# A change to a kernel

A Trainium2 kernel in raw Bass. Each change is traced through the code before it is run; then its result is given, and at the end why.

## The inputs

From the reference program:

~~~python
D_MODEL = 1024
BATCH = 1
SEQ = 256
DEPTH = 2
GRID_W = 64
CTX_LEN = 256
N_MOD = 6
NORM_EPS = 1e-6
NEG_INF = -1e30
ROPE_BASE = 10000.0
Q_BLOCK = 128
A_HEAD_DIM = 64
A_HEADS = D_MODEL // (2 * A_HEAD_DIM)
A_WIDTH = A_HEADS * A_HEAD_DIM
WIN_ROWS_MAX = 8
WIN_COLS = 16
B_WIDTH = D_MODEL // 2
B_CONV = 31
C_WIDTH = D_MODEL // 2
C_CONV = 3
D_QK_DIM = 64
D_V_DIM = 2 * D_QK_DIM
D_HEADS = D_MODEL // (4 * D_QK_DIM)
D_QK_COLS = D_HEADS * 2 * D_QK_DIM
D_WIDTH = D_HEADS * D_V_DIM
EVEN_IN = 3 * A_WIDTH + 2 * B_WIDTH
EVEN_OUT = A_WIDTH + B_WIDTH
ODD_IN = 3 * C_WIDTH + 2 * D_QK_COLS + D_WIDTH
ODD_OUT = C_WIDTH + D_WIDTH
N_GROUPS = 4
EXPERTS_PER_GROUP = 8
N_EXPERTS = N_GROUPS * EXPERTS_PER_GROUP
TOP_K = 2
D_EXPERT = D_MODEL // 4
N_EVEN = (DEPTH + 1) // 2
N_ODD = DEPTH // 2
kernel_name = "hybrid_natten_conformer_shortconv_diffattn_hmoe_dit"
_drawn_inputs = setup_inputs
def setup_inputs(seed: int = 0) -> dict:
    key = jax.random.key(seed)
    ks = iter(jax.random.split(key, 32))
    def nrm(shape, scale):
        return jax.random.normal(next(ks), shape, jnp.float32) * scale
    return {
        "x": nrm((BATCH, SEQ, D_MODEL), 1.0),
        "c": nrm((BATCH, D_MODEL), 1.0),
        "ctx": nrm((BATCH, CTX_LEN, D_MODEL), 1.0),
        "c_ctx": nrm((D_MODEL,), 1.0),
        "w_mod": nrm((DEPTH, D_MODEL, N_MOD * D_MODEL), D_MODEL ** -0.5),
        "b_mod": nrm((DEPTH, N_MOD * D_MODEL), 0.02),
        "norm_mix": 1.0 + nrm((DEPTH, D_MODEL), 0.05),
        "norm_ffn": 1.0 + nrm((DEPTH, D_MODEL), 0.05),
        "norm_final": 1.0 + nrm((D_MODEL,), 0.05),
        "even_w_in": nrm((N_EVEN, D_MODEL, EVEN_IN), D_MODEL ** -0.5),
        "even_w_out": nrm((N_EVEN, EVEN_OUT, D_MODEL), EVEN_OUT ** -0.5),
        "even_rpb": nrm((N_EVEN, A_HEADS, 2 * WIN_ROWS_MAX - 1, 2 * WIN_COLS - 1), 0.02),
        "even_dw": nrm((N_EVEN, B_CONV, B_WIDTH), B_CONV ** -0.5),
        "even_dw_b": nrm((N_EVEN, B_WIDTH), 0.01),
        "even_ln_g": 1.0 + nrm((N_EVEN, B_WIDTH), 0.05),
        "even_ln_b": nrm((N_EVEN, B_WIDTH), 0.01),
        "odd_w_in": nrm((N_ODD, D_MODEL, ODD_IN), D_MODEL ** -0.5),
        "odd_w_out": nrm((N_ODD, ODD_OUT, D_MODEL), ODD_OUT ** -0.5),
        "odd_conv": nrm((N_ODD, C_CONV, C_WIDTH), C_CONV ** -0.5),
        "odd_lambda": nrm((N_ODD, 4, D_QK_DIM), 0.1),
        "odd_subln": 1.0 + nrm((N_ODD, D_V_DIM), 0.05),
        "moe_wg": nrm((DEPTH, D_MODEL, N_GROUPS), D_MODEL ** -0.5),
        "moe_bg": nrm((DEPTH, N_GROUPS), 0.01),
        "moe_we": nrm((DEPTH, D_MODEL, N_EXPERTS), D_MODEL ** -0.5),
        "moe_be": nrm((DEPTH, N_EXPERTS), 0.01),
        "moe_w1": nrm((DEPTH, N_EXPERTS, D_MODEL, D_EXPERT), D_MODEL ** -0.5),
        "moe_w3": nrm((DEPTH, N_EXPERTS, D_MODEL, D_EXPERT), D_MODEL ** -0.5),
        "moe_w2": nrm((DEPTH, N_EXPERTS, D_EXPERT, D_MODEL), D_EXPERT ** -0.5),
    }
def setup_inputs(seed=0):
    import zlib
    import numpy as np
    out = dict(_drawn_inputs(seed))
    spreads = {}
    factors = {'even_rpb': 3.094, 'odd_subln': 2.754}
    for name, (base, spread) in spreads.items():
        noise = np.random.default_rng([zlib.crc32(name.encode()), seed]).standard_normal(out[name].shape)
        drawn = base * np.exp(spread * noise) if base else spread * noise
        out[name] = jnp.asarray(drawn.astype(out[name].dtype))
    for name, factor in factors.items():
        out[name] = (out[name] * factor).astype(out[name].dtype)
    return out
~~~

## The kernel

This version passes the check below. Parts that the changes do not touch are left out, as marked.

~~~python
from contextlib import ExitStack
import numpy as np
import concourse.bass as bass
from concourse import mybir
F32 = mybir.dt.float32
I32 = mybir.dt.int32
F16 = mybir.dt.float16
ALU = mybir.AluOpType
ACT = mybir.ActivationFunctionType
AX = mybir.AxisListType
P = 128
D = 1024
SEQ = 256
# ... lines 14 to 19 left out
NEG = -1e30
# ... lines 21 to 23 left out
PAD = TAPS // 2
# ... lines 25 to 28 left out
EXPERTS = GROUPS * PER_GROUP
BLK = 256
RING = 12
SLOT = NCH * BLK
PER_LOOP = 4
CAP = 64
NBLK = TOK // CAP
SKIP = 2048
MOD_PER_LAYER = 6
BANKS = 8
C_ID, C_SWAP, C_TRI, C_ONE, C_REV, C_IOTA, C_VAL, C_POW, C_OFF = 0, 128, 256, 384, 512, 640, 704, 720, 752
# ... lines 40 to 42 left out
def constants():
# ... lines 44 to 65 left out
    axis, half, f = (i % 64) // 32, (i % 32) // 16, i % 16
# ... lines 67 to 82 left out
def psum_plan():
# ... lines 84 to 88 left out
        for (t, h), bank in LATE_BANKS.items():
# ... lines 90 to 204 left out
    for n, (name, who, wide) in enumerate(jobs):
        if placed[name] is None:
            at += at % wide
            banks = [(at + k) % BANKS for k in range(wide)]
            at += wide
        else:
            banks = [placed[name]]
        drained[who] += 1
        plan[name] = dict(n=n, bank=banks[0], wide=wide, full=n + 1, who=who, drained=drained[who],
# ... lines 214 to 229 left out
    return at
SPARE = {0: {(1, 2): 3, (2, 2): 0, (4, 2): 4, (5, 2): 1, (7, 2): 2, (8, 2): 5},
         1: {(1, 2): 6, (3, 2): 4, (4, 2): 0, (6, 2): 1, (7, 2): 3, (9, 2): 2, (11, 0): 5}}
# ... lines 233 to 240 stand in the diff
        yield from ((e, 0), (e, 1))
        if e:
            yield e - 1, 2
    yield EXPERTS - 1, 2
IN_RING = {l: [w for w in order_of_use() if w not in SPARE[l]] for l in (0, 1)}
# ... lines 246 to 250 left out
def trunk(nc, A):
# ... lines 252 to 254 left out
    with ctx:
        def sb(name, shape, dt=F32):
            return ctx.enter_context(nc.sbuf_tensor(name, shape, dt))
        def sem(name):
            return ctx.enter_context(nc.semaphore(name))
        X = sb("X", [P, 4, D])
        ring = sb("ring", [P, RING, SLOT])
        RH = sb("RH", [P, 4096])
        RT = sb("RT", [P, 4096])
        RAB = sb("RAB", [P, 4096])
        G = sb("G", [P, 2, D])
        mod_rows = sb("mod_rows", [P, MOD_PER_LAYER + 2, BLK])
        modrow, grow = mod_rows[:, 0:MOD_PER_LAYER, :], mod_rows[:, MOD_PER_LAYER:, :]
        const = sb("const", [P, C_END])
        csilu = sb("csilu", [P, NCH, 32])
        zero_one = sb("zero_one", [P, 2, P], F16)
        craw = sb("craw", [P, 2, NCH])
        WR = sb("WR", [P, NCH, 64])
        RB = sb("RB", [P, GROUPS + EXPERTS])
        RM = sb("RM", [P, 2288])
        BIASF = sb("BIAS", [P, SLOT])
# ... lines 276 to 282 stand in the diff
        ps = ctx.enter_context(nc.psum_tensor("ps", [P, BANKS, 512], F32))
        ident = const[:, C_ID:C_ID + P]
        swap = const[:, C_SWAP:C_SWAP + P]
        reverse = const[:, C_REV:C_REV + P]
        ones = const[:, C_ONE:C_ONE + P]
        iota = const[:, C_IOTA:C_IOTA + CAP]
# ... lines 289 to 298 left out
        PROBS = [PR[:, :, :], G[:, 0, :].rearrange("p (h k) -> p h k", h=2), G[:, 1, :].rearrange("p (h k) -> p h k", h=2)]
# ... lines 300 to 304 left out
        Y = RAB[:, 2048:4096].rearrange("p (c t) -> p c t", c=4)
        DP = RAB[:, 2048:4096].rearrange("p (n k) -> p n k", n=4)
        Z = RM[:, :].rearrange("p (c s t) -> p c s t", c=4, s=2)
# ... lines 308 to 312 left out
        BIAS = BIASF[:, 0:1536].rearrange("p (h j k) -> p h j k", h=4, j=6)
        LAMROW, LAM_JUNK = BIASF[:, 1536:1792], BIASF[:, 1792:1920].rearrange("p (i n) -> p i n", i=2)
        COS, SIN = BIASF[:, 0:SEQ], BIASF[:, SEQ:2 * SEQ]
        GY = PR[:, 0, :]
# ... lines 317 to 321 left out
        back = [RAB[:, 0:2048], RAB[:, 2048:4096], RH[:, 2048:4096], RM[:, 0:2048]]
        XG = RH[:, 0:2048].rearrange("p (b d) -> p b d", b=4)
        YS = RH[:, 2048:3072].rearrange("p (b d) -> p b d", b=2)
        XGX, YSX = RH[:, 3072:3584], RH[:, 3584:4096]
        XT = RT[:, 0:1024].rearrange("p (b j a s) -> p b j a s", b=2, j=4, a=2)
        XTX = RT[:, 1024:1536].rearrange("p (j a s) -> p j a s", j=4, a=2)
        SA = RT[0:CAP, 1536:2048].rearrange("p (b f) -> p b f", b=2)
        HID = RT[0:CAP, 2048:2560].rearrange("p (b f) -> p b f", b=2)
# ... lines 330 to 338 stand in the diff
        sumsq = small[:, 0:20].rearrange("p (k t) -> p k t", k=5)
        root = small[:, 20:40].rearrange("p (k t) -> p k t", k=5)
# ... lines 341 to 348 stand in the diff
        rsum = small[:, 112:116]
        lam = small[:, 116:124]
        subln = small[:, 124:125]
        sublns = small[:, 125:126]
        dss = small[:, 128:136]
        droot = small[:, 136:144]
        drstd = small[:, 144:152]
        topw = small[:, 152:160].rearrange("p (t k) -> p t k", t=4)
# ... lines 357 to 369 left out
        choices, ranked = temp(272, 2, 4, EXPERTS), temp(528, 2, 4, EXPERTS)
# ... lines 371 to 421 left out
        gidx_ready, sidx_ready = sem("gidx_ready"), sem("sidx_ready")
        gathered = [sem(f"gathered{i}") for i in range(4)]
        scattered = [sem(f"scattered{i}") for i in range(2)]
# ... lines 425 to 427 left out
        y_full, y_ready = sem("y_full"), sem("y_ready")
        x_gidx, x_gathered, x_scattered = sem("x_gidx"), sem("x_gathered"), sem("x_scattered")
        x_xT_full, x_xT_ready = sem("x_xT_full"), sem("x_xT_ready")
        x_up_full, x_gate_ready, x_hid_ready = sem("x_up_full"), sem("x_gate_ready"), sem("x_hid_ready")
# ... lines 432 to 437 stand in the diff
        y_scaled = sem("y_scaled")
        stored = sem("stored")
        lam_sums, lam_exp, lam_ready = sem("lam_sums"), sem("lam_exp"), sem("lam_ready")
# ... lines 441 to 448 left out
        tokens = [P * tiles_of[l] for l in (0, 1)]
        hrow = [nc.dram_tensor(f"hrow{l}", [2 * tokens[l], 512], F32).ap() for l in (0, 1)]
        gate_row = {(l, v): nc.dram_tensor(f"gate_row{l}{v}", [2, D], F32).ap() for l in (0, 1) for v in (2, 5)}
        pair_out = [nc.dram_tensor(f"pair_out{l}", [4 * tokens[l], 512], F32).ap() for l in (0, 1)]
# ... lines 453 to 478 left out
        def load_result_gate(eng):
            for half in (0, 1):
                eng.dma_start(GY[CAP * half:CAP * (half + 1), :],
                              gate_row[1, 5][0:1, 512 * half:512 * (half + 1)].broadcast_to([CAP, 512])).then_inc(ld_gate[1, 5], 16)
        def load_gate(eng, l, v):
            streams = (LATENT, CONTEXT)[:2 - l]
            eng.wait_ge(gate_stored[l, v], 16 * len(streams))
            for s in streams:
                eng.dma_start(G[:, s, :], gate_row[l, v][s:s + 1, :].broadcast_to([P, D])).then_inc(ld_gate[l, v], 16)
# ... lines 488 to 507 left out
        def router_weights(eng, l):
# ... lines 509 to 514 left out
            eng.dma_start(RB[:, 0:GROUPS], A["moe_bg"][l:l + 1, :].broadcast_to([P, GROUPS])).then_inc(ld_router[l], 16)
            eng.dma_start(RB[:, GROUPS:], A["moe_be"][l:l + 1, :].broadcast_to([P, EXPERTS])).then_inc(ld_router[l], 16)
        def gate_loaded(eng, l, v):
            eng.wait_ge(ld_gate[l, v], 16 * (2 - l))
        def chained(eng, semaphore):
            count = [0]
            def step(ins, wait=True):
                count[0] += 1
                ins.then_inc(semaphore, 1)
# ... lines 524 to 529 left out
        def _(sp):
# ... lines 531 to 557 left out
            def experts(l):
                base = at[f"moe{l}"]
                assert slots_filled[0] == base
                def weight(slot, landing, i, q, k):
                    e = i * PER_LOOP + q
                    one = slice(e, e + 1) if isinstance(e, int) else bass.ds(e, 1)
# ... lines 564 to 581 left out
                ahead = iter(IN_RING[l])
# ... lines 583 to 705 left out
        def _(pe):
            order = iter(plan)
            used = [0]
# ... lines 709 to 713 left out
            def close(mm):
                mm.then_inc(psum_full, 1)
# ... lines 716 to 718 left out
            def freed(mm):
                if free_due[0]:
                    mm.then_inc(ring_free, free_due[0])
                    free_due[0] = 0
# ... lines 723 to 874 left out
            def experts(l):
                n0, base = EXPERTS * l, at[f"moe{l}"]
# ... lines 877 to 879 left out
                def T(i, q, start=False):
                    n, b = i * PER_LOOP + (n0 + q), q % 2
                    pe.wait_ge(gathered[q % 4], (i + ((n0 + q) // 4 + 1)) * 16)
# ... lines 883 to 899 left out
                def U(i, q, start=False):
# ... lines 901 to 905 left out
                    up(w, lambda c: XT[:, b, c % 4, c // 4, :], ps[:, 2 + b, :]).then_inc(up_full, 1)
# ... lines 907 to 922 left out
                def Dn(i, q):
                    n, b = i * PER_LOOP + (n0 + q), q % 2
                    pe.wait_ge(hidT_ready, n + 1)
                    w = weight(i, q, 2)
                    down(w, lambda f: HT[:, q % 4, f, :], ps[:, 5 + b, :]).then_inc(y_full, 1)
# ... lines 928 to 935 left out
                def more(i, q, count):
                    w = [weight(i, q, k, wait=False) for k in (0, 1)]
                    bank = ps[:, 7, :]
                    with pe.If(count > 0):
                        with pe.Fori(0, count):
                            pe.wait_ge(x_y_ready, pe.snap(extras))
                            pe.reg_add(extras, extras, 1)
                            x = pe.snap(extras)
                            pe.wait_ge(x_gathered, x * 16)
                            for j in range(4):
                                mm = pe.transpose(bank[:, P * j:P * (j + 1)], XGX[:, j:512:4], ident)
                            mm.then_inc(x_xT_full, 1)
                            pe.wait_ge(x_xT_ready, x)
                            up(w, lambda c: XTX[:, c % 4, c // 4, :], bank).then_inc(x_up_full, 1)
                            pe.wait_ge(x_hid_ready, x)
                            pe.sem_inc(pe_passed, 1)
                            for f in (0, 1):
                                mm = pe.transpose(bank[:, CAP * f:CAP * (f + 1)], HIDX[:, f:BLK:2],
                                                  ident[0:CAP, 0:CAP])
                            mm.then_inc(x_hidT_full, 1)
                            pe.wait_ge(x_hidT_ready, x)
                            down(weight(i, q, 2), lambda f: HTX[:, f, :], bank).then_inc(x_y_full, 1)
                def used(i, q, ks):
                    free(sum(not isinstance(i, int) or (PER_LOOP * i + q, k) not in SPARE[l] for k in ks))
                def step(i, q, count, ahead=True):
                    if ahead:
                        T(*job_after(i, q, 1))
# ... lines 963 to 998 stand in the diff
                U(0, 0, start=(l == 0))
                emptied(1)
                T(0, 1, start=(l == 0))
# ... lines 1002 to 1005 left out
                more(0, 0, c[0])
                used(0, 0, (0, 1))
# ... lines 1008 to 1013 left out
                with pe.Fori(PEELED, LAST_GROUP) as i:
                    c = extra_counts(pe, l, i)
                    for q in range(PER_LOOP):
# ... lines 1017 to 1028 stand in the diff
            pe.wait_ge(ld_const, 16)
            for t in NORM_ORDER[0]:
                transpose_tile(0, t)
# ... lines 1032 to 1163 left out
            banks = {(t, h): open_bank("out", 0, t, h) for t in (3, 2) for h in (0, 1)}
# ... lines 1165 to 1188 left out
            def stream_T(s):
                banks = [open_bank("xT", s, i) for i in range(4)]
# ... lines 1191 to 1275 left out
            banks = {(t, h): bank_of(("out", 1, t, h)) for t in (1, 0) for h in (0, 1)}
# ... lines 1277 to 1308 left out
        def _(act):
            step = chained(act, act_step)
            def drain(out, bank, func=ACT.Copy, **kw):
# ... lines 1312 to 1318 left out
            for s in (LATENT, CONTEXT):
                act.dma_start(modrow[s:P:32, :, :],
                              A["b_mod"][0].rearrange("(v j n) -> j v n", j=4, n=BLK)).then_inc(ld_bmod, 16)
                for k, name in enumerate(("norm_mix", "norm_ffn")):
                    act.dma_start(grow[s:P:32, k, :], A[name][0].rearrange("(j n) -> j n", n=BLK)).then_inc(ld_bmod, 16)
# ... lines 1324 to 1328 left out
            def first_norm_tile(t):
                act.wait_ge(ld_x if t < 2 else ld_ctx, 16)
                step(act.activation(H[:, t, :], X[:, t, :], ACT.Square, accum_out=sumsq[:, 0, t:t + 1]))
                act.activation(root[:, 0, t:t + 1], sumsq[:, 0, t:t + 1], ACT.Sqrt,
                               scale=1.0 / D, bias=eps).then_inc(norm_root, 1)
            def squares_of(l, t, h, after=False):
# ... lines 1335 to 1343 left out
                else:
                    act.activation(root[:, k, t:t + 1], part[:, 1:2], ACT.Sqrt,
                                   scale=1.0 / D, bias=part[:, 2:3]).then_inc(norm_root, 1)
            def combine_pair(l, first):
                units = [(t, h) for t in TILE_ORDER[tiles_of[l]][first:first + 2] for h in (0, 1)]
                if first:
                    for t, h in units:
                        y = back[t][:, D * h:D * h + 512]
                        act.wait_ge(y_back[t][h], 16)
                        act.activation(y, y, ACT.Identity, scale=topw[:, t, 0:1]).then_inc(y_scaled, 1)
                for t, h in units:
                    squares_of(l, t, h, after=True)
            def stream_T(s):
                for i in (1, 3):
                    bank = full(act, "xT", s, i)
                    for r in (0, 1):
                        ins = act.activation(hT[:, 2 * i + r, SEQ * s:SEQ * (s + 1)], bank[:, SEQ * r:SEQ * (r + 1)], ACT.Identity,
                                             scale=cols[:, 2, 1, r, i, s:s + 1], bias=cols[:, 2, 0, r, i, s:s + 1])
                    ins.then_inc(act_drained, 1)
# ... lines 1363 to 1368 left out
            def modulated(l, t):
# ... lines 1370 to 1373 left out
                for j in range(4):
                    c = 4 + j
                    ins = act.activation(hT[:, c, P * t:P * (t + 1)], bank[:, P * j:P * (j + 1)], ACT.Identity,
                                         scale=cols[:, k, 1, c % 2, c // 2, s:s + 1], bias=cols[:, k, 0, c % 2, c // 2, s:s + 1])
                ins.then_inc(act_drained, 1)
# ... lines 1379 to 1403 left out
            def experts(l):
                n0 = EXPERTS * l
                def copy_xT(i, q):
                    n, b = i * PER_LOOP + (n0 + q), q % 2
                    act.wait_ge(xT_full, n + 1)
                    act.activation(XT[:, b, :, :, :].rearrange("p j a s -> p (j a s)"), ps[:, b, :],
                                   ACT.Copy).then_inc(xT_ready, 1)
                def silu(i, q):
                    n, b = i * PER_LOOP + (n0 + q), q % 2
                    act.wait_ge(up_full, n + 1)
                    act.activation(SA[:, b, :], ps[0:CAP, 2 + b, 0:BLK], ACT.Silu).then_inc(gate_ready, 1)
# ... lines 1415 to 1427 stand in the diff
                        with act.Fori(0, count):
                            act.reg_add(extras, extras, 1)
                            x = act.snap(extras)
                            act.wait_ge(x_xT_full, x)
                            act.activation(XTX.rearrange("p j a s -> p (j a s)"), bank, ACT.Copy).then_inc(x_xT_ready, 1)
                            act.wait_ge(x_up_full, x)
                            act.activation(SAX, bank[0:CAP, 0:BLK], ACT.Silu).then_inc(x_gate_ready, 1)
                            if l == 0:
                                act.wait_ge(x_y_full, x)
                                act.activation(YSX, bank, ACT.Copy).then_inc(x_y_ready, 1)
                def one(i, q, count, ahead=True):
                    if ahead:
                        copy_xT(*job_after(i, q, 1))
                    silu(i, q)
                    more(q, count)
                    if l == 0:
                        copy_y(i, q - 1)
                copy_xT(0, 0)
                silu(0, 0)
                copy_xT(0, 1)
                act.wait_ge(extra_ready, l + 1)
                c = extra_counts(act, l, 0)
                more(0, c[0])
                for q in range(1, PER_LOOP):
                    one(0, q, c[q])
                with act.Fori(1, LAST_GROUP) as i:
                    c = extra_counts(act, l, i)
                    for q in range(PER_LOOP):
# ... lines 1456 to 1466 stand in the diff
                first_norm_tile(t)
            act.wait_ge(ld_c, 64)
            act.activation(csilu[:, :, 0:2], craw[:, :, :].rearrange("p s c -> p c s"), ACT.Silu).then_inc(c_silu, 1)
# ... lines 1470 to 1489 left out
            for f in (0, 1):
                bank = full(act, "u", 0, f)
                for s in (LATENT, CONTEXT):
                    ins = act.activation(Z[:, f, s, PAD:PAD + SEQ], bank[:, SEQ * s:SEQ * (s + 1)], ACT.Identity,
                                         bias=first_shift[:, 2 * f + s:2 * f + s + 1])
                ins.then_inc(act_drained, 1)
            def exps(n):
# ... lines 1497 to 1499 left out
                for hh in (0, 1):
                    ins = act.activation(PROBS[n % 3][:, hh, keys], bank[:, hh, keys], ACT.Exp, bias=nmax[:, 2 * n + hh:2 * n + hh + 1],
                                         accum_out=sums[:, 2 * (n % 4) + hh:2 * (n % 4) + hh + 1])
                ins.then_inc(act_drained, 1)
# ... lines 1504 to 1580 left out
            def diff_exps(n):
                act.wait_ge(max_ready, UNITS + n + 1)
                for m in (0, 1):
                    drain(DP[:, 2 * (n % 2) + m, :], ps[:, plan["DS", n, m]["bank"], :], ACT.Exp,
# ... lines 1585 to 1633 left out
        def _(dve):
# ... lines 1635 to 1642 left out
            def modulation(l, v):
# ... lines 1644 to 1649 left out
                if v in (1, 4):
                    drained(dve, "mod", l, v)
                    dve.scalar_tensor_tensor(out=modrow[:, v, :], in0=modrow[:, v, :], scalar=1.0,
                                             in1=grow[:, v // 4, :], op0=ALU.add, op1=ALU.mult).then_inc(row_scale, 1)
# ... lines 1654 to 1669 left out
            def modulated(l, t):
# ... lines 1671 to 1674 left out
                for c in range(4):
                    ins = dve.tensor_scalar(hT[:, c, P * t:P * (t + 1)], bank[:, P * c:P * (c + 1)],
# ... lines 1677 to 1739 left out
            def route(l):
# ... lines 1741 to 1746 left out
                for k in (0, 1):
                    step(dve.tensor_tensor(rows_of[:, k * T:(k + 1) * T, :, :],
                                           choices[:, k, 0:T, :].unsqueeze(2).broadcast_to([P, T, 2, EXPERTS]),
                                           const[:, C_VAL + 8 * k:C_VAL + 8 * k + 2 * T].rearrange("p (t v) -> p t v", v=2)
                                           .unsqueeze(3).broadcast_to([P, T, 2, EXPERTS]), ALU.mult), wait=False)
                bank = full(dve, "rank", l)
                step(dve.tensor_tensor(ranked[:, :, 0:T, :], choices[:, :, 0:T, :],
                                       bank[:, 0:EXPERTS * T].rearrange("p (t e) -> p t e", t=T).unsqueeze(1)
                                       .broadcast_to([P, 2, T, EXPERTS]), ALU.mult), wait=False)
# ... lines 1756 to 1760 left out
                def hot(j):
# ... lines 1762 to 1764 left out
                    dve.scalar_tensor_tensor(
# ... lines 1766 to 1768 left out
                        op1=ALU.is_equal).then_inc(slot_hot, 1)
# ... lines 1770 to 1786 left out
                step(dve.tensor_scalar(idx[:, 1:n_blocks, 0, :], later[:, :, 0, :], const[:, C_OFF:C_OFF + 1], None, ALU.add), wait=False)
                step(dve.tensor_scalar(idx[:, 0, 1, :], bank[:, 0:EXPERTS], const[:, C_OFF + 1:C_OFF + 2], None, ALU.add), wait=False)
                done(dve.tensor_scalar(idx[:, 1:n_blocks, 1, :], later[:, :, 1, :], const[:, C_OFF + 1:C_OFF + 2], None, ALU.add))
# ... lines 1790 to 1793 left out
                step(dve.tensor_reduce(gsum[:, 0:T], rexp[:, 0:T, :], AX.X, ALU.add))
                step(dve.scalar_tensor_tensor(out=gsum[:, 0:T], in0=rexp[:, 4, 0:T], scalar=1.0, in1=gsum[:, 0:T],
                                              op0=ALU.add, op1=ALU.mult))
# ... lines 1797 to 1803 stand in the diff
                                       .rearrange("p (k t) -> p k t", k=2)[:, :, 0:2].unsqueeze(3).broadcast_to(of_token), ALU.mult))
                dve.tensor_tensor(late_of, late_by_choice[:, :, 0, :, :], late_by_choice[:, :, 1, :, :], ALU.add).then_inc(routed, 1)
            extras = dve.alloc_register("dve_extras")
            dve.reg_mov(extras, 0)
            def experts(l):
                n0 = EXPERTS * l
                def hidden(i, q):
                    n, b = i * PER_LOOP + (n0 + q), q % 2
                    dve.wait_ge(gate_ready, n + 1)
                    dve.tensor_tensor(HID[:, b, :], SA[:, b, :], ps[CAP:P, 2 + b, 0:BLK], ALU.mult).then_inc(hid_ready, 1)
                def copy_hT(i, q):
                    n, b = i * PER_LOOP + (n0 + q), q % 2
                    dve.wait_ge(hidT_full, n + 1)
                    dve.tensor_copy(HT[:, q % 4, :, ::-1], ps[:, 4, P * b:P * (b + 1)]
                                    .rearrange("p (f s) -> p f s", f=2)).then_inc(hidT_ready, 1)
                def more(q, count):
                    bank = ps[:, 7, :]
                    with dve.If(count > 0):
                        with dve.Fori(0, count):
                            dve.reg_add(extras, extras, 1)
                            x = dve.snap(extras)
                            dve.wait_ge(x_gate_ready, x)
                            dve.tensor_tensor(HIDX, SAX, bank[CAP:P, 0:BLK], ALU.mult).then_inc(x_hid_ready, 1)
                            dve.wait_ge(x_hidT_full, x)
                            dve.tensor_copy(HTX.rearrange("p f s -> p (f s)"), bank[:, 0:P]).then_inc(x_hidT_ready, 1)
                            if l == 1:
                                dve.wait_ge(x_y_full, x)
                                dve.tensor_tensor(YSX, bank, GY, ALU.mult).then_inc(x_y_ready, 1)
# ... lines 1832 to 1850 stand in the diff
                    more(q, count)
                    if l == 1:
                        gated_y(i, q - 1)
                if l == 1:
                    dve.wait_ge(ld_gate[1, 5], 32)
                hidden(0, 0)
                dve.wait_ge(extra_ready, l + 1)
                c = extra_counts(dve, l, 0)
                more(0, c[0])
                for q in range(1, PER_LOOP):
                    one(0, q, c[q])
                with dve.Fori(1, LAST_GROUP) as i:
                    c = extra_counts(dve, l, i)
# ... lines 1864 to 1875 stand in the diff
                        for h in (0, 1):
                            half = slice(512 * h, 512 * (h + 1))
                            dve.wait_ge(y_back[t][h], 32)
                            step(dve.scalar_tensor_tensor(out=X[:, t, half], in0=back[t][:, D * h + 512:D * (h + 1)],
                                                          scalar=topw[:, t, 1:2], in1=X[:, t, half],
                                                          op0=ALU.mult, op1=ALU.add))
                    for h in (0, 1):
                        half = slice(512 * h, 512 * (h + 1))
# ... lines 1884 to 1888 left out
                        dve.wait_ge(y_back[t][h], 16)
# ... lines 1890 to 1905 left out
            def stream_T(s):
                for i in (0, 2):
                    bank = full(dve, "xT", s, i)
                    for r in (0, 1):
                        ins = dve.tensor_scalar(hT[:, 2 * i + r, SEQ * s:SEQ * (s + 1)], bank[:, SEQ * r:SEQ * (r + 1)],
# ... lines 1911 to 1958 left out
            def maxima(n):
# ... lines 1960 to 1969 left out
                dve.tensor_scalar(nmax[:, 2 * n:2 * n + 2], small[:, 96:98], -1.0, None, ALU.mult).then_inc(max_ready, 1)
# ... lines 1971 to 1991 left out
            for ct in range(4):
                ins = dve.scalar_tensor_tensor(out=Y[:, ct, :], in0=bank, scalar=-1.0 / 512, in1=Y[:, ct, :],
                                               op0=ALU.mult, op1=ALU.add)
                ins.then_inc(centred, 1)
# ... lines 1996 to 2021 left out
            normed_tile(1, 1)
            norm_and_logits(0, (3, 2))
# ... lines 2024 to 2029 stand in the diff
            context_pair()
            for t in (3, 2):
# ... lines 2032 to 2039 left out
            def diff_maxima(n):
                banks = [full(dve, "DS", n, m) for m in (0, 1)]
                for m in (0, 1):
                    step(dve.tensor_reduce((m1, m2)[m], banks[m], AX.X, ALU.max), wait=False)
                step.sync()
                dve.tensor_scalar(nmax[:, 2 * n:2 * n + 2], small[:, 96:98], -1.0, None, ALU.mult).then_inc(max_ready, 1)
# ... lines 2046 to 2120 left out
        def _(pool):
# ... lines 2122 to 2124 left out
            pool.memset(grow[:, :, :], 0.0).then_inc(zeroed, 1)
            pool.memset(RM[:, :], 0.0).then_inc(z_clear, 1)
            def mask(h):
                pool.wait_ge(ld_bias[h % 4], 32 * (h // 4 + 1))
                for half in (0, 1):
# ... lines 2130 to 2133 left out
                    ins = pool.affine_select(out=hi, in_=hi, compare_op=ALU.is_ge, fill=NEG, base=54,
# ... lines 2135 to 2137 left out
                    else:
                        ins.then_inc(bias_ready, 1)
# ... lines 2140 to 2142 left out
            def experts(l):
                n0 = EXPERTS * l
                pool.wait_ge(h_stored, 16 * (4 if l == 0 else 6))
                drained(pool, "slots", l, 0)
                def first_gather(q):
                    pool.indirect_dma_start(out=XG[:, q, :], out_offset=None, in_=hrow[l],
                                            in_offset=bass.IndirectOffsetOnAxis(ap=idx[:, 0, 0, q:q + 1], axis=0),
                                            bounds_check=2 * tokens[l] - 1, oob_is_err=False).then_inc(gathered[q], 16)
                def gather(i, q):
# ... lines 2152 to 2154 left out
                    col = idx[:, 0, 0, e:e + 1] if isinstance(e, int) else idx[:, 0, 0, bass.ds(e, 1)]
# ... lines 2156 to 2158 left out
                    pool.indirect_dma_start(out=XG[:, q % 4, :], out_offset=None, in_=hrow[l],
                                            in_offset=bass.IndirectOffsetOnAxis(ap=GIDX[q % 4], axis=0),
                                            bounds_check=2 * tokens[l] - 1, oob_is_err=False).then_inc(gathered[q % 4], 16)
                def scatter(i, q):
                    n, b = i * PER_LOOP + (n0 + q), q % 2
                    pool.wait_ge(y_ready, n + 1)
# ... lines 2165 to 2175 stand in the diff
                        pool.indirect_dma_start(out=pair_out[l],
                                                out_offset=bass.IndirectOffsetOnAxis(ap=idx[:, 0, 1, e:e + 1], axis=0),
                                                in_=YS[:, 1, :], in_offset=None, bounds_check=4 * tokens[l] - 1,
                                                oob_is_err=False).then_inc(late_zeroed, 16)
# ... lines 2180 to 2182 left out
                def fetch(e, k):
# ... lines 2184 to 2190 left out
                    pool.indirect_dma_start(out=XGX, out_offset=None, in_=hrow[l],
                                            in_offset=bass.IndirectOffsetOnAxis(ap=GIDXX, axis=0),
                                            bounds_check=2 * tokens[l] - 1, oob_is_err=False).then_inc(x_gathered, 16)
                def finish():
# ... lines 2195 to 2198 left out
                    pool.indirect_dma_start(out=pair_out[l],
                                            out_offset=bass.IndirectOffsetOnAxis(ap=SIDXX, axis=0),
                                            in_=YSX, in_offset=None, bounds_check=4 * tokens[l] - 1,
                                            oob_is_err=False).then_inc(x_scattered, 16)
                def ahead(i, q, count):
                    with pool.If(count > 0):
                        fetch(i * PER_LOOP + q, 0)
                def more(i, q, count):
                    with pool.If(count > 0):
                        with pool.If(count > 1):
                            with pool.Fori(0, count - 1) as k:
                                finish()
                                fetch(i * PER_LOOP + q, k + 1)
                        finish()
                def one(i, q, counts, first=False):
                    more(i, q, counts[q])
                    if q + 1 < PER_LOOP:
                        ahead(i, q + 1, counts[q + 1])
                    else:
                        ahead(i + 1, 0, extra_counts(pool, l, i + 1)[0])
                    gather(i + 1, q)
                    if not first:
                        scatter(i, q - 1)
# ... lines 2222 to 2227 left out
                for q in range(PER_LOOP):
                    one(0, q, counts, first=(q == 0))
                with pool.Fori(1, LAST_GROUP) as i:
                    counts = extra_counts(pool, l, i)
                    for q in range(PER_LOOP):
                        one(i, q, counts)
                counts = extra_counts(pool, l, LAST_GROUP)
                for q in range(PER_LOOP):
# ... lines 2236 to 2256 stand in the diff
                    ct = 2 * b + f
                    drained(pool, "g", b, f)
                    z = Z[:, ct, :, PAD:PAD + SEQ]
# ... lines 2260 to 2282 left out
~~~

## The check

Each version is built for the chip and then run in the instruction-level simulator with its race detector on. The run must end, and the outputs must be finite and agree with the reference within bounds. A version can fail by a data race, a semaphore race, a deadlock, NaN or inf, wrong values, a read of memory that it has not written, or a refusal by the build. The simulator fills memory that was never written with NaN and refuses most reads of bytes that still belong to an earlier tile.

## Change 1, to the kernel above

~~~diff
--- before.py
+++ after.py
@@ -233,8 +233,9 @@
 MOE_SLOTS = [3 * EXPERTS - len(SPARE[l]) for l in (0, 1)]
 LAST_GROUP = EXPERTS // PER_LOOP - 1
 PEELED = 3
-LATE = (EXPERTS - 2, EXPERTS - 1)
+LATE = (EXPERTS - 3, EXPERTS - 2, EXPERTS - 1)
 LATE_TILES = (1, 0)
+SCATTERED = [sum(e % 2 == b for e in range(LATE[0])) for b in (0, 1)]
 LATE_BANKS = {(1, 0): 0, (1, 1): 1, (0, 0): 2, (0, 1): 4}
 def order_of_use():
     for e in range(EXPERTS):
@@ -276,7 +277,7 @@
         PR = sb("PR", [P, 2, 512])
         chan = sb("chan", [P, 4, 40])
         cols = sb("cols", [P, 4, 2, 2, 4, 2])
-        small = sb("small", [P, 216])
+        small = sb("small", [P, 228])
         idx = sb("idx", [P, NBLK, 2, EXPERTS], I32)
         sidx = sb("sidx_all", [P, 24], I32)
         extra_i = sb("extra_i", [1, 2, EXPERTS // PER_LOOP], I32)
@@ -330,9 +331,10 @@
         SAX, HIDX = RT[0:CAP, 2560:2816], RT[0:CAP, 2816:3072]
         HT = RT[:, 3456:3968].rearrange("p (b f s) -> p b f s", b=4, f=2)
         HTX = RT[:, 3328:3456].rearrange("p (f s) -> p f s", f=2)
-        late_hot = BIASF[:, 512:1024].rearrange("p (t e n) -> p t e n", t=2, e=2)
-        late_T = BIASF[:, 1024:1536].rearrange("p (t e n) -> p t e n", t=2, e=2)
-        first_weight = BIASF[:, 1536:1792].rearrange("p (t n) -> p t n", t=2)
+        late_hot = BIASF[:, 512:1280].rearrange("p (t e n) -> p t e n", t=2, e=3)
+        late_T = BIASF[:, 1280:2048].rearrange("p (t e n) -> p t e n", t=2, e=3)
+        first_weight = grow[:, 0, :].rearrange("p (t n) -> p t n", t=2)
+        late_rows = [XG[:, 0, :], YS[:, 0, :], YS[:, 1, :]]
         GIDX = [sidx[:, 2 * b:2 * b + 1] for b in range(4)]
         SIDX = [sidx[:, 8 + 2 * b:9 + 2 * b] for b in range(2)]
         GIDXX, SIDXX = sidx[:, 12:13], sidx[:, 14:15]
@@ -341,8 +343,8 @@
         rstd = small[:, 40:60].rearrange("p (k t) -> p k t", k=5)
         eps = small[:, 60:61]
         nmax = small[:, 64:96]
-        late_by_choice = small[:, 64:80].rearrange("p (v k t e) -> p v k t e", v=2, k=2, t=2)
-        late_of = small[:, 80:88].rearrange("p (v t e) -> p v t e", v=2, t=2)
+        late_by_choice = small[:, 64:88].rearrange("p (v k t e) -> p v k t e", v=2, k=2, t=2)
+        late_of = small[:, 216:228].rearrange("p (v t e) -> p v t e", v=2, t=2)
         m1 = small[:, 96:97]
         m2 = small[:, 97:98]
         sums = small[:, 100:108]
@@ -432,6 +434,7 @@
         x_hidT_full, x_hidT_ready = sem("x_hidT_full"), sem("x_hidT_ready")
         x_y_full, x_y_ready = sem("x_y_full"), sem("x_y_ready")
         late_zeroed = sem("late_zeroed")
+        late_scattered = [sem(f"late_scattered{e}") for e in range(len(LATE))]
         late_hot_ready, late_full, late_ready = sem("late_hot_ready"), sem("late_full"), sem("late_ready")
         most_stored, pairs_stored = sem("most_stored"), sem("pairs_stored")
         y_back = [[sem(f"y_back{t}{h}") for h in (0, 1)] for t in range(4)]
@@ -963,36 +966,45 @@
                     Hd(i, q - 1)
                     U(i, q)
                     if isinstance(i, int) and (i, q) == (LAST_GROUP, 1):
-                        pe.wait_ge(late_ready, l + 1)
+                        late_slots(1, LATE_TILES[1])
+                        pe.wait_ge(late_ready, 2 * l + 2)
                     more(i, q, count)
                     used(i, q, (0, 1))
                     Dn(i, q - 1)
                     used(i, q - 1, (2,))
-                def late_slots():
+                def late_slots(n, t):
                     bank = ps[:, 7, :]
                     pe.wait_ge(x_y_ready, pe.snap(extras))
-                    pe.wait_ge(late_hot_ready, l + 1)
-                    for t in (0, 1):
-                        for e in (0, 1):
-                            at_bank = P * (2 * t + e)
-                            mm = pe.transpose(bank[:, at_bank:at_bank + P], late_hot[:, t, e, :], ident)
-                            freed(mm)
+                    pe.wait_ge(late_hot_ready, 2 * l + n + 1)
+                    if n:
+                        pe.wait_ge(late_ready, 2 * l + n)
+                    for e in range(len(LATE)):
+                        mm = pe.transpose(bank[:, P * e:P * (e + 1)], late_hot[:, t, e, :], ident)
+                        freed(mm)
                     mm.then_inc(late_full, 1)
+                def late_added(banks, t, e):
+                    pe.wait_ge(y_ready, n0 + LATE[e] + 1)
+                    for h in (0, 1):
+                        p = slice(CAP * h, CAP * (h + 1))
+                        mm = pe.matmul(banks[t, h], late_T[p, t, e, :], late_rows[e][p, :], start=(e == 0), stop=False)
+                        freed(mm)
+                def first_choices(banks, t):
+                    for h in (0, 1):
+                        pe.wait_ge(y_back[t][h], 16 * (l + 1))
+                        close(pe.matmul(banks[t, h], first_weight[:, t, :], back[t][:, D * h:D * h + 512],
+                                        start=False, stop=True))
                 def late_results():
                     banks = {(t, h): open_bank("late", l, t, h) for t, h in LATE_BANKS}
-                    pe.wait_ge(late_ready, l + 1)
-                    for t in LATE_TILES:
-                        for e, expert in enumerate(LATE):
-                            pe.wait_ge(y_ready, n0 + expert + 1)
-                            for h in (0, 1):
-                                p = slice(CAP * h, CAP * (h + 1))
-                                mm = pe.matmul(banks[t, h], late_T[p, t, e, :], YS[p, expert % 2, :],
-                                               start=(e == 0), stop=False)
-                                freed(mm)
-                        for h in (0, 1):
-                            pe.wait_ge(y_back[t][h], 16 * (l + 1))
-                            close(pe.matmul(banks[t, h], first_weight[:, t, :], back[t][:, D * h:D * h + 512],
-                                            start=False, stop=True))
+                    late_added(banks, 1, 0)
+                    Dn(LAST_GROUP, PER_LOOP - 1)
+                    used(LAST_GROUP, PER_LOOP - 1, (2,))
+                    late_added(banks, 1, 1)
+                    late_added(banks, 0, 0)
+                    late_added(banks, 0, 1)
+                    late_added(banks, 1, 2)
+                    first_choices(banks, 1)
+                    late_added(banks, 0, 2)
+                    first_choices(banks, 0)
                 emptied(0)
                 T(0, 0, start=(l == 0))
                 emptied(2)
@@ -1017,12 +1029,10 @@
                         step(i, q, c[q])
                 c = extra_counts(pe, l, LAST_GROUP)
                 step(LAST_GROUP, 0, c[0])
-                late_slots()
+                late_slots(0, LATE_TILES[0])
                 for q in range(1, PER_LOOP):
                     step(LAST_GROUP, q, c[q], ahead=(q + 1 < PER_LOOP))
                 Hd(LAST_GROUP, PER_LOOP - 1)
-                Dn(LAST_GROUP, PER_LOOP - 1)
-                used(LAST_GROUP, PER_LOOP - 1, (2,))
                 late_results()
                 pe.wait_ge(y_ready, n0 + EXPERTS)
                 pe.wait_ge(x_y_ready, pe.snap(extras))
@@ -1415,13 +1425,19 @@
                 def copy_y(i, q):
                     n, b = i * PER_LOOP + (n0 + q), q % 2
                     act.wait_ge(y_full, n + 1)
-                    act.wait_ge(scattered[b], (i * 2 + (n0 + q) // 2) * 16)
+                    act.wait_ge(scattered[b], (i * 2 + (q // 2 + l * SCATTERED[b])) * 16)
                     if isinstance(i, int) and PER_LOOP * i + q == 1:
-                        act.wait_ge(late_zeroed, 32)
+                        act.wait_ge(late_zeroed, 16 * len(LATE))
                     act.activation(YS[:, b, :], ps[:, 5 + b, :], ACT.Copy).then_inc(y_ready, 1)
-                def late_slots():
-                    act.wait_ge(late_full, l + 1)
-                    act.activation(late_T.rearrange("p t e n -> p (t e n)"), ps[:, 7, :], ACT.Copy).then_inc(late_ready, 1)
+                def copy_late_y(e):
+                    act.wait_ge(y_full, n0 + LATE[e] + 1)
+                    if e:
+                        act.wait_ge(scattered[e - 1], (LAST_GROUP * 2 + 2 - e + l * SCATTERED[e - 1]) * 16)
+                    act.activation(late_rows[e], ps[:, 5 + LATE[e] % 2, :], ACT.Copy).then_inc(y_ready, 1)
+                def late_slots(n, t):
+                    act.wait_ge(late_full, 2 * l + n + 1)
+                    act.activation(late_T[:, t, :, :].rearrange("p e n -> p (e n)"), ps[:, 7, 0:P * len(LATE)],
+                                   ACT.Copy).then_inc(late_ready, 1)
                 def more(q, count):
                     bank = ps[:, 7, :]
                     with act.If(count > 0):
@@ -1456,11 +1472,21 @@
                         one(i, q, c[q])
                 c = extra_counts(act, l, LAST_GROUP)
                 one(LAST_GROUP, 0, c[0])
-                late_slots()
+                late_slots(0, LATE_TILES[0])
                 for q in range(1, PER_LOOP):
-                    one(LAST_GROUP, q, c[q], ahead=(q + 1 < PER_LOOP))
+                    if q + 1 < PER_LOOP:
+                        copy_xT(LAST_GROUP, q + 1)
+                    silu(LAST_GROUP, q)
+                    if q == 1:
+                        late_slots(1, LATE_TILES[1])
+                    more(q, c[q])
+                    if l == 0:
+                        if q == 1:
+                            copy_y(LAST_GROUP, 0)
+                        else:
+                            copy_late_y(q - 2)
                 if l == 0:
-                    copy_y(LAST_GROUP, PER_LOOP - 1)
+                    copy_late_y(2)
                 table(ACT.Sqrt)
             act.wait_ge(dve_zeroed, 1)
             for t in TILE_ORDER[4]:
@@ -1797,7 +1823,7 @@
                 step(dve.reciprocal(topw[:, 0:T, 0], gsum[:, 0:T]))
                 dve.wait_ge(extra_ready, l + 1)
                 step(dve.tensor_tensor(topw[:, 0:T, 1], rexp[:, 4, 0:T], topw[:, 0:T, 0], ALU.mult))
-                of_late, of_token = choices[:, :, 0:2, LATE[0]:EXPERTS], [P, 2, 2, 2]
+                of_late, of_token = choices[:, :, 0:2, LATE[0]:EXPERTS], [P, 2, 2, len(LATE)]
                 step(dve.tensor_tensor(late_by_choice[:, 0, :, :, :], of_late, topw[:, 0:2, :].rearrange("p t k -> p k t")
                                        .unsqueeze(3).broadcast_to(of_token), ALU.mult), wait=False)
                 step(dve.tensor_tensor(late_by_choice[:, 1, :, :, :], of_late, rank_of[:, 0:2 * T]
@@ -1832,19 +1858,22 @@
                 def gated_y(i, q):
                     n, b = i * PER_LOOP + (n0 + q), q % 2
                     dve.wait_ge(y_full, n + 1)
-                    dve.wait_ge(scattered[b], (i * 2 + (n0 + q) // 2) * 16)
+                    dve.wait_ge(scattered[b], (i * 2 + (q // 2 + l * SCATTERED[b])) * 16)
                     if isinstance(i, int) and PER_LOOP * i + q == 1:
-                        dve.wait_ge(late_zeroed, 64)
+                        dve.wait_ge(late_zeroed, 32 * len(LATE))
                     dve.tensor_tensor(YS[:, b, :], ps[:, 5 + b, :], GY, ALU.mult).then_inc(y_ready, 1)
-                def late_slots():
+                def gated_late_y(e):
+                    dve.wait_ge(y_full, n0 + LATE[e] + 1)
+                    if e:
+                        dve.wait_ge(scattered[e - 1], (LAST_GROUP * 2 + 2 - e + l * SCATTERED[e - 1]) * 16)
+                    dve.tensor_tensor(late_rows[e], ps[:, 5 + LATE[e] % 2, :], GY, ALU.mult).then_inc(y_ready, 1)
+                def late_slots(t):
                     dve.wait_ge(routed, l + 1)
-                    for t in (0, 1):
-                        for e in (0, 1):
-                            dve.tensor_scalar(late_hot[:, t, e, :].rearrange("p (h n) -> p h n", h=2),
-                                              iota[:, ::-1].unsqueeze(1).broadcast_to([P, 2, CAP]),
-                                              late_of[:, 1, t, e:e + 1], late_of[:, 0, t, e:e + 1], ALU.is_equal, ALU.mult)
-                        ins = dve.tensor_scalar(first_weight[:, t, :], ident, topw[:, t, 0:1], None, ALU.mult)
-                    ins.then_inc(late_hot_ready, 1)
+                    for e in range(len(LATE)):
+                        dve.tensor_scalar(late_hot[:, t, e, :].rearrange("p (h n) -> p h n", h=2),
+                                          iota[:, ::-1].unsqueeze(1).broadcast_to([P, 2, CAP]),
+                                          late_of[:, 1, t, e:e + 1], late_of[:, 0, t, e:e + 1], ALU.is_equal, ALU.mult)
+                    dve.tensor_scalar(first_weight[:, t, :], ident, topw[:, t, 0:1], None, ALU.mult).then_inc(late_hot_ready, 1)
                 def one(i, q, count):
                     copy_hT(i, q - 1)
                     hidden(i, q)
@@ -1864,12 +1893,21 @@
                     for q in range(PER_LOOP):
                         one(i, q, c[q])
                 c = extra_counts(dve, l, LAST_GROUP)
-                late_slots()
-                for q in range(PER_LOOP):
-                    one(LAST_GROUP, q, c[q])
+                for t in LATE_TILES:
+                    late_slots(t)
+                one(LAST_GROUP, 0, c[0])
+                for q in range(1, PER_LOOP):
+                    copy_hT(LAST_GROUP, q - 1)
+                    hidden(LAST_GROUP, q)
+                    more(q, c[q])
+                    if l == 1:
+                        if q == 1:
+                            gated_y(LAST_GROUP, 0)
+                        else:
+                            gated_late_y(q - 2)
                 copy_hT(LAST_GROUP, PER_LOOP - 1)
                 if l == 1:
-                    gated_y(LAST_GROUP, PER_LOOP - 1)
+                    gated_late_y(2)
             def late_pair(l):
                 for t in LATE_TILES:
                     if l == 1:
@@ -2024,6 +2062,7 @@
             route(0)
             experts(0)
             late_pair(0)
+            dve.wait_ge(late_scattered[0], 16)
             for t in (1, 0):
                 normed_tile(2, t)
             stream_T(LATENT)
@@ -2165,11 +2204,17 @@
                     e = i * PER_LOOP + q
                     col = idx[:, 0, 1, e:e + 1] if isinstance(e, int) else idx[:, 0, 1, bass.ds(e, 1)]
                     pool.tensor_copy(SIDX[b], col).then_inc(sidx_ready, 1)
-                    pool.wait_ge(sidx_ready, n + 1)
+                    pool.wait_ge(sidx_ready, n + 1 - len(LATE) * l)
                     pool.sem_inc(pool_passed, 1)
                     pool.indirect_dma_start(out=pair_out[l], out_offset=bass.IndirectOffsetOnAxis(ap=SIDX[b], axis=0),
                                             in_=YS[:, b, :], in_offset=None, bounds_check=4 * tokens[l] - 1,
                                             oob_is_err=False).then_inc(scattered[b], 16)
+                def late_scatter(e):
+                    pool.wait_ge(y_ready, n0 + LATE[e] + 1)
+                    pool.indirect_dma_start(out=pair_out[l],
+                                            out_offset=bass.IndirectOffsetOnAxis(ap=idx[:, 0, 1, LATE[e]:LATE[e] + 1], axis=0),
+                                            in_=late_rows[e], in_offset=None, bounds_check=4 * tokens[l] - 1,
+                                            oob_is_err=False).then_inc(late_scattered[e], 16)
                 def late_zeros():
                     step(pool.memset(YS[:, 1, :], 0.0))
                     for e in LATE:
@@ -2236,21 +2281,21 @@
                     more(LAST_GROUP, q, counts[q])
                     if q + 1 < PER_LOOP:
                         ahead(LAST_GROUP, q + 1, counts[q + 1])
-                    if q + 1 < PER_LOOP:
+                    if q < 2:
                         scatter(LAST_GROUP, q - 1)
-                pool.wait_ge(late_zeroed, 32 * (l + 1))
+                pool.wait_ge(late_zeroed, 16 * len(LATE) * (l + 1))
                 for b in (0, 1):
-                    pool.wait_ge(scattered[b], 16 * ((n0 + EXPERTS) // 2 - 1))
+                    pool.wait_ge(scattered[b], 16 * SCATTERED[b] * (l + 1))
                 stored(pool.snap(extras))
                 pool.sem_inc(most_stored, 1)
                 if l == 0:
                     for t in LATE_TILES:
                         for h in (0, 1):
                             pool.wait_ge(y_back[t][h], 16)
-                    for q in (PER_LOOP - 2, PER_LOOP - 1):
-                        scatter(LAST_GROUP, q)
-                    for b in (0, 1):
-                        pool.wait_ge(scattered[b], 16 * EXPERTS // 2)
+                    for e in range(len(LATE)):
+                        late_scatter(e)
+                    for e in range(len(LATE)):
+                        pool.wait_ge(late_scattered[e], 16)
                     pool.sem_inc(pairs_stored, 1)
             for b in (0, 1):
                 for f in (0, 1):
~~~

### Trace

1. Hunks in order.
   - `LATE` becomes (29, 30, 31), with `SCATTERED` = [15, 14].
   - `small` grows from 216 to 228 columns.
   - `late_hot` is BIASF 512:1280 and `late_T` is 1280:2048. `first_weight` moves to `grow[:, 0, :]`. `late_rows` is XG slot 0, YS 0, YS 1.
   - `late_by_choice` is small 64:88 and `late_of` is 216:228.
   - Three `late_scattered` semaphores are added.
   - PE: `late_slots` runs per tile on bank 7, and `late_results` is interleaved with `Dn(31)`.
   - ACT: new `scattered` counts, `copy_late_y`, split `late_slots`.
   - DVE: `route` shapes, `gated_late_y`, split `late_slots`, a wait on `late_scattered[0]`.
   - Pool: `sidx_ready` offset, `late_scatter`, end counts.

2. Shapes.
   - 2·3·128 = 768, so `late_hot` ends at 1280 and `late_T` at 2048. BIASF has SLOT = 8·256 = 2048 columns.
   - `late_by_choice` is 2·2·2·3 = 24 and `late_of` is 2·2·3 = 12, ending at 228.
   - `choices[..., 29:32]` is [P,2,2,3], equal to `of_token`.
   - Three transposes fill columns 0:384 of bank 7, and ACT reads `0:P * len(LATE)` = 384.
   - SBUF growth is 48 bytes per partition; the total cannot be formed from the printed lines.

3. Does `first_weight` destroy a norm row still needed? `modulation` reads `grow[:, v // 4, :]`, row 0 for v = 1. Layer 1's mix modulation must precede `stream_T(LATENT)`, which uses `cols[:, 2, ...]`. On DVE the calls from `route(0)` through `experts(0)`, `late_pair(0)`, the new wait, `normed_tile` and `stream_T` are contiguous with no `modulation` between. The v = 1 product of layer 1 therefore comes before `late_slots` on DVE. Row 1, used by v = 4, is not touched. The load lines are left out, but that product had to follow its load.

4. `scattered` by hand. Layer 0 scatters experts 0 to 28: 15 even, 14 odd.
   - `copy_y(0, 0)`: 0. Middle trip, i = 3, q = -1: b = 1 and 6 - 1 = 5 earlier odd scatters (1, 3, 5, 7, 9), correct for expert 11. `copy_y(7, 0)`: 14, the even experts 0 to 26.
   - `copy_late_y(1)` writes YS 0 after 14 + 2 - 1 = 15, so expert 28 has left. `copy_late_y(2)` writes YS 1 after 14, so expert 27 has left.
   - Layer 1 adds 15 or 14, giving 30 and 28 for the late rows, the exact totals reached.
   - The pool issues scatters 27 and 28 under `if q < 2`, so nothing waits for a missing scatter.

5. `sidx_ready`: layer 0 gives 29 increments. The first scatter of layer 1 has n = 32 and waits for 33 - 3 = 30. Before it rewrites `SIDX[0]`, `y_ready` carries DVE's wait on 15·16. `late_zeroed` gets 48 per layer, against waits of 48 and 96. Closed.

6. Is XG slot 0 free when expert 29's result lands? Its last gather is expert 28's, read by PE in T(28). `copy_late_y(0)` waits for `y_full` = 30, which PE raises in Dn(29), long after T(28). The pool makes no gather beyond group 7. The bank is 5 + 29 % 2 = 6, where Dn(29) wrote all 128 rows, so no row is left unwritten. Experts 30 and 31 use banks 5 and 6 likewise.

7. Bank 7 handover. DVE builds tile 1, then tile 0. PE's first `late_slots` waits for `late_hot_ready` 2l+1. The second waits for 2l+2 and for `late_ready` 2l+1, so ACT has emptied the bank. PE then waits for 2l+2 before `more(…, 1)`. ACT's order agrees: `late_slots(0)`, `copy_xT` of 30, `silu` of 29, `late_slots(1)`, then `more(1)`. The wait on `x_y_ready` covers extras before each use. No cycle appears.

8. Could `late_added(banks, 1, 0)` ahead of Dn(31) collide or deadlock? It writes banks 0 and 1. T(31) in bank 1 was copied before U(31). It waits for `y_ready` 30, which ACT gives at q = 2 and needs only Dn(29), in PE step 30. Bank 4 holds Hd(31) until `copy_hT`, and Dn(31) waits for `hidT_ready` 32 before any tile 0 matmul touches bank 4. Bank 2's last product was read before Hd(31). Dn(31) overwrites bank 6 after `y_ready` 30 has shown expert 29 copied. Closed for both layers: in layer 1 DVE runs `gated_late_y(0)` at q = 2.

9. Accumulation flags. Each bank gets `start` at e = 0 only, then adds e = 1, e = 2 and the first choices. The Trainium skill's PSUM page says that a `first_mm` clears only its own bank, and the four groups sit in four banks. Halves h = 0 and h = 1 are different row tiles in different banks. The closes go (1,0), (1,1), (0,0), (0,1), the order of `LATE_BANKS`.

10. `y_ready` totals: ACT in layer 0 and DVE in layer 1 increment for 28, 29, 30, 31 in order, so 32 per layer. `freed` after `used(31, (2,))` attaches to the next `late_added`, after Dn(31), so a slot is not released early.

11. DRAM. `late_scatter` runs after `late_zeroed` and after `y_back` of tiles 1 and 0 reads 16, so the zeros have landed and the late tiles have been read. `pairs_stored` follows all three completions. The DMA page of the Trainium skill names the full semaphore count as the proof of landing; each of the three has its own semaphore.

12. New long-lived read: the layer 0 scatter of expert 29 reads RH 0:512 while the next norm starts. DVE waits for `late_scattered[0]` at 16 before `normed_tile(2, t)`. Does ACT write there earlier, as `first_norm_tile` writes squares into `H[:, t, :]`? The body of `squares_of` and the definition of `H` are left out. If `H` is RH, squares of tile 3 there would strike RH 3072 and up, half of tile 2's `back[2]`; if tile 3 is combined first, that hints at another destination, which is not proved. The printed lines show no unordered write.

13. YS 0 and 1 are read by `late_scatter` and PE before `pairs_stored` and the closes; layer 1's first memset of YS 1 follows on the pool queue after the waits. LAM_JUNK at 1792 now shares bytes with `late_T`, but DVE uses it before `route(0)`, and ACT waits for `lam_sums` before `experts(0)`. `nmax` is rewritten only by later attention on DVE.

14. Forecast: counts, banks and shapes agree in both layers. The riskiest new access is the scatter of expert 29 out of XG slot 0, closed for DVE by `dve.wait_ge(late_scattered[0], 16)`. The residual risk is ACT's hidden square destination. A pass is expected.

Verdict before the run: it passes the check (chance of passing: 72 in 100).

### Result

The version passed the check.

## Why change 1 passed

A near version failed with a semaphore race:

~~~text
SemaphoreRace: DVE (I-9775) waits for semaphore $191 scattered1 >= 240, which can be met by Pool (I-12399) (incremented it to 240) and also by Pool (I-12407) (incremented it to 256): on hardware the wait may pass after either.
~~~

From that version to this one (the hunks that bear on the fault; 6 others are left out):

~~~diff
--- before.py
+++ after.py
@@ -434,4 +435,5 @@
         x_y_full, x_y_ready = sem("x_y_full"), sem("x_y_ready")
         late_zeroed = sem("late_zeroed")
+        late_scattered = [sem(f"late_scattered{e}") for e in range(len(LATE))]
         late_hot_ready, late_full, late_ready = sem("late_hot_ready"), sem("late_full"), sem("late_ready")
         most_stored, pairs_stored = sem("most_stored"), sem("pairs_stored")
@@ -2061,5 +2063,5 @@
             experts(0)
             late_pair(0)
-            dve.wait_ge(scattered[1], 16 * (EXPERTS // 2 - 1))
+            dve.wait_ge(late_scattered[0], 16)
             for t in (1, 0):
                 normed_tile(2, t)
@@ -2213,5 +2215,5 @@
                                             out_offset=bass.IndirectOffsetOnAxis(ap=idx[:, 0, 1, LATE[e]:LATE[e] + 1], axis=0),
                                             in_=late_rows[e], in_offset=None, bounds_check=4 * tokens[l] - 1,
-                                            oob_is_err=False).then_inc(scattered[LATE[e] % 2], 16)
+                                            oob_is_err=False).then_inc(late_scattered[e], 16)
                 def late_zeros():
                     step(pool.memset(YS[:, 1, :], 0.0))
@@ -2293,6 +2295,6 @@
                     for e in range(len(LATE)):
                         late_scatter(e)
-                    for b in (0, 1):
-                        pool.wait_ge(scattered[b], 16 * EXPERTS // 2)
+                    for e in range(len(LATE)):
+                        pool.wait_ge(late_scattered[e], 16)
                     pool.sem_inc(pairs_stored, 1)
             for b in (0, 1):
~~~

The fragile place is the end of layer 0, where expert 29's result is scattered out of `XG[:, 0, :]`. That row lies in RH, and DVE guards it with a wait before `normed_tile(2, t)`.

The near version let the late scatters share the ordinary semaphores through `.then_inc(scattered[LATE[e] % 2], 16)`. Layer 0 has 14 ordinary odd scatters, so `scattered[1]` stands at 224. Expert 29 takes it to 240 and expert 31 to 256. DVE's `dve.wait_ge(scattered[1], 16 * (EXPERTS // 2 - 1))` asks for 240, and nothing makes expert 31's scatter wait for DVE or for the completion of expert 29's scatter. The message reports this: 240 is reached by one Pool instruction and 256 by another. They are likely the scatters of experts 29 and 31, since it does not name the experts.

This version gives each late scatter its own semaphore. `late_scattered[0]` is raised once, to 16, and only under `if l == 0`. So `dve.wait_ge(late_scattered[0], 16)` can be met by one increment alone.

The message points to the rule: a wait must not also be satisfiable by an increment that is ordered neither after the wait nor after the increments that the wait counted. The Trainium skill's DMA page gives the chip-side reason: engines finish independently, so two DMAs in flight on one semaphore can fill each other's count.

The trace in hindsight. The forecast was right. Steps 11 and 12 decide it: each late scatter has its own semaphore, and DVE waits for `late_scattered[0]` at 16. Neither asks whether a later increment could also meet that wait, which is the near version's fault; the facts they record do close it. Step 4's 5, 14, 15, 30 and 28 and step 5's 30, 48 and 96 hold. Step 3 (modulation order), step 12 (`H`, `squares_of`) and step 13 (the use of LAM_JUNK) rest on left-out lines. Step 13 also passes over `LAMROW`, at 1536:1792, which `late_T` covers too. The pass settles these doubts for the simulator only.

To carry over. When DMAs are moved to a late phase, list every increment of the semaphore they raise and check that no unordered later one can also meet another engine's wait on an earlier one.
